# A change to a kernel

A Trainium2 kernel in raw Bass. Each change is traced through the code before it is run; then its result is given, and at the end why.

## The inputs

From the reference program:

~~~python
D_MODEL = 1024
BATCH = 1
SEQ = 256
DEPTH = 1
ATT_Q_HEADS = 8
ATT_KV_HEADS = 2
ATT_HEAD_DIM = 64
WINDOW = 128
ATT_BLOCK = 128
GLA_HEADS = 4
GLA_DK = 64
GLA_DV = 128
GLA_GATE_RANK = 16
GLA_GATE_NORMALIZER = 16.0
GLA_CHUNK = 64
N_EXPERTS = 32
TOP_K = 4
D_EXPERT = 1024
SWIGLU_LIMIT = 7.0
SWIGLU_ALPHA = 1.702
MOE_BLOCK = 128
NORM_EPS = 1e-6
ATT_WIDTH = ATT_Q_HEADS * ATT_HEAD_DIM
ATT_KV_WIDTH = ATT_KV_HEADS * ATT_HEAD_DIM
GLA_K_WIDTH = GLA_HEADS * GLA_DK
GLA_V_WIDTH = GLA_HEADS * GLA_DV
MIX_WIDTH = ATT_WIDTH + GLA_V_WIDTH
IN_SPLITS = (ATT_WIDTH, ATT_KV_WIDTH, ATT_KV_WIDTH, GLA_K_WIDTH, GLA_K_WIDTH, GLA_V_WIDTH, GLA_V_WIDTH, GLA_GATE_RANK)
IN_WIDTH = 2 * ATT_WIDTH + 2 * ATT_KV_WIDTH + 2 * GLA_K_WIDTH + 2 * GLA_V_WIDTH + GLA_GATE_RANK - ATT_WIDTH
D_FF = 2816
A_HEADS = 8
A_HEAD_DIM = 64
A_WIDTH = A_HEADS * A_HEAD_DIM
MOBA_BLOCK = 256
MOBA_TOPK = 3
Q_CHUNK = 64
G_GROUPS = 8
G_CHUNK = 128
G_WIDTH = 512
G_GROUP_DIM = G_WIDTH // G_GROUPS
def setup_inputs(seed=0):
    out = dict(first_inputs(seed))
    for name, value in second_inputs(seed + 1).items():
        if name != "x":
            out[name + "_2"] = value
    return out
def setup_inputs(seed=0):
    import zlib
    import numpy as np
    out = dict(_drawn_inputs(seed))
    spreads = {}
    factors = {'g_post_mix': 4.626,
     'g_post_ffn': 8.0,
     'g_gla_norm': 2.715,
     'sinks': 4.359,
     'b_router': 3.606,
     'b_mlp1': 7.807,
     'b_mlp2': 8.0,
     'ffn1_norm_2': 2.792,
     'mix_norm_2': 2.812,
     'gmlp_ln_g_2': 8.0,
     'gmlp_ln_b_2': 45.82,
     'gmlp_b_s_2': 3.798,
     'b_gate_2': 8.0,
     'ffn2_norm_2': 3.149}
    for name, (base, spread) in spreads.items():
        noise = np.random.default_rng([zlib.crc32(name.encode()), seed]).standard_normal(out[name].shape)
        drawn = base * np.exp(spread * noise) if base else spread * noise
        out[name] = __import__('jax').numpy.asarray(drawn.astype(out[name].dtype))
    for name, factor in factors.items():
        out[name] = (out[name] * factor).astype(out[name].dtype)
    return out
~~~

## The kernel

This version passes the check below. Parts that the changes do not touch are left out, as marked.

~~~python
from contextlib import ExitStack
import concourse.bass as bass
from concourse import mybir
F32 = mybir.dt.float32
U32 = mybir.dt.uint32
I32 = mybir.dt.int32
ALU = mybir.AluOpType
ACT = mybir.ActivationFunctionType
AX = mybir.AxisListType
P = 128
S = 256
D = 1024
TT = S // P
KC = D // P
HALF = 512
# ... lines 16 to 18 left out
GH, DK, DV, RANK = 4, 64, 128, 16
# ... lines 20 to 30 left out
SLOTS = 12
N_ADA = 6 * 4
N_MIX1 = N_ADA + 10 + 4
# ... lines 34 to 38 left out
def build(nc, a, out):
    ctx = ExitStack()
    with ctx:
        sb = lambda name, shape, dt=F32: ctx.enter_context(nc.sbuf_tensor(name, shape, dt))
        sem = lambda name: ctx.enter_context(nc.semaphore(name))
        ring = sb("ring", [P, SLOTS, 2048])
        PS = ctx.enter_context(nc.psum_tensor("PS", [P, 8, HALF], F32))
        X = sb("X", [P, TT, D])
        H = sb("H", [P, TT, D])
        HT = sb("HT", [P, KC, S])
        mod = sb("mod", [P, 6, D])
        gains = sb("gains", [P, 4, D])
# ... lines 51 to 56 left out
        before = sb("before", [P, P])
        ones = sb("ones", [P, P])
        iota = sb("iota", [P, S])
        restart = sb("restart", [P, 2 * S])
        jgrid = sb("jgrid", [1, MAXOVER * E])
        jgrid3 = jgrid[:].rearrange("p (j e) -> p j e", e=E)
        scr = sb("scr", [P, 9440])
        def cut(*shape, at, parts=P, of=None):
            n = 1
            for x in shape:
                n *= x
            v = (scr if of is None else of)[0:parts, at:at + n]
            if len(shape) == 1:
                return v
            names = "abcd"[:len(shape)]
            return v.rearrange(f"p ({' '.join(names)}) -> p {' '.join(names)}",
                               **{c: x for c, x in zip(names[1:], shape[1:])})
        modf = mod[:].rearrange("p a b -> p (a b)")
# ... lines 75 to 78 left out
        gqT = cut(2, S, at=1792)
        gkT = cut(2, S, at=2304)
# ... lines 81 to 87 stand in the diff
        gb = cut(8, at=0, of=vec)
        ggn = cut(DV, at=8, of=vec)
        sinkb = cut(4, 2, at=136, of=vec)
        craw = cut(KC, at=144, of=vec)
# ... lines 92 to 99 left out
        k2 = cut(2, S, at=6608)
        q2 = cut(2, S, at=7120)
# ... lines 102 to 108 stand in the diff
        mixT = HT
        q2T = cut(4, S, at=0)
# ... lines 111 to 114 left out
        sc2 = cut(2, HALF, at=5120)
        PT2 = cut(2, HALF, at=6144)
        attT = cut(4, S, at=7168)
# ... lines 118 to 161 left out
        zeros = cut(HALF, at=1536)
        landed = [sem(f"landed{s}") for s in range(SLOTS)]
        weights_used = sem("weights_used")
        over_landed = [sem(f"over_landed{s}") for s in range(SLOTS)]
# ... lines 166 to 176 stand in the diff
        var_ready = sem("var_ready")
        std_ready = sem("std_ready")
        h_ready = sem("h_ready")
        turn_ps = sem("turn_ps")
        turn_act, turn_dve = sem("turn_act"), sem("turn_dve")
        ev1_dve, ev1_act = sem("ev1_dve"), sem("ev1_act")
# ... lines 183 to 190 left out
        s_oev = [sem("s_oev_a"), sem("s_oev_b")]
        gla_pe, gla_dve, gla_act = sem("gla_pe"), sem("gla_dve"), sem("gla_act")
# ... lines 193 to 219 left out
        w_ada, w_in, w_out = kp(a["w_ada"][0]), kp(a["w_in"][0]), kp(a["w_out"][0])
        slot_k2 = lambda n: ring[:, n % SLOTS, :].rearrange("p (k n) -> p k n", k=2)
        slot_k4 = lambda n: ring[:, n % SLOTS, :].rearrange("p (k n) -> p k n", k=4)
        slot_k8 = lambda n: ring[:, n % SLOTS, :].rearrange("p (k n) -> p k n", k=8)
        two_rows = lambda w, j, c0=0: (slot_k2, w[:, 2 * j:2 * j + 2, c0:c0 + D])
# ... lines 225 to 234 stand in the diff
            gates = [(slot_k4, w_g[:, 4 * j:4 * j + 4, s * HALF:(s + 1) * HALF]) for s in range(4) for j in range(2)]
            return [columns(w_in2, 256 * c) for c in range(10)] + gates + \
# ... lines 237 to 244 left out
        def _(sp):
            def load(n, chunk):
                view, src = chunk
# ... lines 248 to 254 stand in the diff
                if j < 8:
                    half, k = j // 4, j % 4
                    src = a["w_mlp1"][0, bass.ds(e, 1), 2 * k * P:(2 * k + 2) * P, half * D:(half + 1) * D]
                else:
                    k = j - 8
                    src = a["w_mlp2"][0, bass.ds(e, 1), 2 * k * P:(2 * k + 2) * P, :]
                return src.rearrange("e (k p) n -> p (e k) n", p=P)
            with sp.Fori(0, E) as e:
                for j in range(N_MOE):
                    n = C_MOE + j
                    sp.wait_ge(weights_used, e * N_MOE + (n - SLOTS + 1))
                    sp.dma_start(slot_k2(n), expert_chunk(e, j)).then_inc(landed[n % SLOTS], 16)
            sp.wait_ge(r_dve, R_LIST)
            n_over = sp.value_load(listi[0:1, 32:33], min_val=0, max_val=MAXOVER)
            with sp.If(n_over > 0):
                sp.wait_ge(weights_used, C_FFN1)
                sp.sem_inc(over_used, SLOTS)
# ... lines 272 to 303 left out
            for t in range(TT):
                sp.wait_ge(x_ver, 5 * TT + t + 1)
                sp.dma_start(out[0, t * P:(t + 1) * P, :], H[:, t, :]).then_inc(stored, 16)
            sp.wait_ge(stored, 16 * TT)
        @block.gpsimd
        def _(pool):
            steps = [0]
            def step(ins):
# ... lines 312 to 331 stand in the diff
                           allow_small_or_imprecise_dtypes=True))
            pool.wait_ge(consts, steps[0])
            def select(t, pattern, op, fill, base, cm):
# ... lines 335 to 340 stand in the diff
            select(glamask[:], [[1, P]], ALU.is_ge, 0.0, 0, -1)
# ... lines 342 to 358 stand in the diff
            pool.dma_start(lnb, row(a["gmlp_ln_b_2"][0])).then_inc(load_mix2, 16)
            pool.dma_start(bsT, a["gmlp_b_s_2"][0].rearrange("g i -> i g"),
                           allow_slow_non_contiguous=True).then_inc(load_mix2, 16)
# ... lines 362 to 367 stand in the diff
        SCB, TPB, OB = 4, 6, 2
        ATTN = [(qT, kT2, lambda b: b // 2, va, lambda b, par: (b // 2) * HD),
                (q2T, k2T, lambda b: b, v2, lambda b, par: (2 * b + par) * HD)]
        SCORES, PROBT = (sc, sc2), (PT, PT2)
        MASKS = ((causal0, window1), (causal0, causal1))
        @block.tensor
# ... lines 374 to 389 stand in the diff
                    for hf in range(2):
                        for k in range(4):
# ... lines 392 to 396 left out
            def cols_out(n, c0, M, bank, off):
                for k in range(KC):
                    mm = pe.matmul(PS[0:M, bank, off:off + S], slot_k8(n)[:, k, c0:c0 + M], HT[:, k, :],
                                   start=(k == 0), stop=(k == KC - 1))
                return mm
# ... lines 402 to 406 left out
            def two_cols(n, bank):
                arrived(n)
                cols_out(n, 0, P, bank, 0)
                cols_out(n, P, P, bank, S).then_inc(weights_used, 1)
            def two_tiles(n, bank):
                arrived(n)
                rows_out(n, 0, S, 0, bank, 0)
                rows_out(n, 0, S, 1, bank, S).then_inc(weights_used, 1)
# ... lines 415 to 424 left out
            def attention(z, fill):
                q, kk, kb, v, vc = ATTN[z]
                def scores(u):
                    n, par, blks = UNITS[u]
                    W = P * (n + 1)
                    if u >= 2:
                        pe.wait_ge(s_sc[z], u - 1)
                    for i, b in enumerate(blks):
                        mm = pe.matmul(PS[:, SCB + u % 2, i * W:(i + 1) * W],
                                       q[par * HD:(par + 1) * HD, b, n * P:(n + 1) * P],
                                       kk[par * HD:(par + 1) * HD, kb(b), 0:W], start=True, stop=True)
                    mm.then_inc(s_ps[z], 1)
                def turn_probs(u):
                    pe.wait_ge(s_p[z], u + 1)
                    if u >= 2:
                        pe.wait_ge(s_tev[z], u - 1)
                    for i in range(4):
                        mm = pe.transpose(PS[:, TPB + u % 2, i * P:(i + 1) * P],
                                          SCORES[z][:, u % 2, i * P:(i + 1) * P], ident[:])
                    mm.then_inc(s_tps[z], 1)
                def values(u):
                    n, par, blks = UNITS[u]
                    pe.wait_ge(s_tev[z], u + 1)
                    for i, b in enumerate(blks):
                        for kt in range(n + 1):
                            at = (i * (n + 1) + kt) * P
                            mm = pe.matmul(PS[par * HD:(par + 1) * HD, OB + b // 2, (b % 2) * S + n * P:(b % 2) * S + (n + 1) * P],
                                           v[:, kt, vc(b, par):vc(b, par) + HD], PROBT[z][:, u % 2, at:at + P],
                                           start=(kt == 0), stop=(kt == n))
                    mm.then_inc(s_o[z], 1)
                scores(0)
                scores(1)
                for u in range(NU):
                    fill(u)
                    turn_probs(u)
                    if u + 2 < NU:
                        scores(u + 2)
                    values(u)
            pe.wait_ge(c_cols, 2)
# ... lines 464 to 495 stand in the diff
                    for b in range(2):
                        mm = pe.matmul(PS[:, 4 + par, (2 * t + b) * P:(2 * t + b + 1) * P],
# ... lines 498 to 510 stand in the diff
                    for par in range(2):
                        mm = pe.matmul(PS[par * DK:(par + 1) * DK, 0 if c % 2 else 7, (2 * (c // 2) + b) * DV:(2 * (c // 2) + b + 1) * DV],
                                       k2t[r0:r0 + CH, c // 2, b * P + par * DK:b * P + (par + 1) * DK],
# ... lines 514 to 521 stand in the diff
                        pe.matmul(PS[:, 1 + par, (2 * t + b) * DV:(2 * t + b + 1) * DV],
                                  AT0[:, par, 2 * t + b, :], gv[:, t, (2 * b + par) * DV:(2 * b + par + 1) * DV],
                                  start=(t == 0 and b == 0), stop=False, skip_group_check=True)
            pe.wait_ge(gla_dve, G_ST)
            for par in range(2):
                for c in range(1, NCH):
                    r0 = (c % 2) * CH
                    for b in range(2):
                        mm = pe.matmul(PS[r0:r0 + CH, 1 + par, (2 * (c // 2) + b) * DV:(2 * (c // 2) + b + 1) * DV],
                                       q2[par * DK:(par + 1) * DK, b, c * CH:(c + 1) * CH],
# ... lines 532 to 537 stand in the diff
                    mm = pe.transpose(PS[:, 6 + h // 2, (h % 2) * S + t * P:(h % 2) * S + (t + 1) * P],
# ... lines 539 to 544 stand in the diff
            for t in range(TT):
                for k in range(KC):
                    mm = pe.matmul(PS[:, 4, t * E:(t + 1) * E], HT[:, k, t * P:(t + 1) * P], wr[:, k, :],
                                   start=(k == 0), stop=(k == KC - 1))
            mm.then_inc(r_pe, 1)
            pe.wait_ge(r_dve, R_SEL)
            pe.matmul(PS[:, 5, 0:E], before[:], Sel[:, 0, :], start=True, stop=True)
# ... lines 552 to 568 left out
            def expert_pass(s, i):
                def chunk(j):
# ... lines 571 to 625 left out
            def ffn(c0, f):
                def chunk(n, i):
# ... lines 628 to 713 left out
        def _(act):
            count = [0]
            def link(ins):
                count[0] += 1
                ins.then_inc(act_step, 1)
                act.wait_ge(act_step, count[0])
            def norm(stage, src):
                for t in range(TT):
                    act.activation(H[:, t, :], src(t), ACT.Square, accum_out=ss[:, t:t + 1]).then_inc(sq_ready, 1)
                act.wait_ge(var_ready, stage + 1)
                act.activation(ss[:], ss[:], ACT.Sqrt).then_inc(std_ready, 1)
            def turned(stage):
                for t in range(TT):
                    act.wait_ge(turn_ps, 4 * stage + 2 * t + 1)
                    act.activation(HT[:, 0:4, t * P:(t + 1) * P], bank4(4 + 2 * t), ACT.Copy).then_inc(turn_act, 1)
            def bank4(b):
# ... lines 730 to 736 stand in the diff
                    act.wait_ge(s_sc[z], u + 1)
                    if z == 0:
                        act.activation(am[:, u % 2, 3, 0:len(blks)], am[:, u % 2, 3, 0:len(blks)], ACT.Exp)
                    for i in range(len(blks)):
                        p = SCORES[z][:, u % 2, i * W:(i + 1) * W]
                        ins = act.activation(p, p, ACT.Exp, bias=am[:, u % 2, 1, i:i + 1], accum_out=am[:, u % 2, 2, i:i + 1])
                    ins.then_inc(s_exp[z], 1)
                def evac(u):
                    act.wait_ge(s_tps[z], u + 1)
                    if u >= 2:
                        act.wait_ge(s_o[z], u - 1)
                    act.activation(PROBT[z][:, u % 2, :], PS[:, TPB + u % 2, :], ACT.Copy).then_inc(s_tev[z], 1)
# ... lines 749 to 771 stand in the diff
            two = lambda v: v.rearrange("p b c j -> p b (c j)")
            for b in range(2):
# ... lines 774 to 779 left out
            act.activation(q1.rearrange("p b s -> p (b s)"), flat(tmp), ACT.Exp, scale=gn)
# ... lines 781 to 796 stand in the diff
            for b in range(2):
                act.activation(mixT[:, 4 + 2 * b:6 + 2 * b, :], bank2(6 + b), ACT.Copy).then_inc(gla_act, 1)
            psum_row = lambda t: PS[:, 2 * t:2 * t + 2, :].rearrange("p a b -> p (a b)")
            act.wait_ge(weights_used, N_MIX1)
            norm(1, psum_row)
            act.wait_ge(x_ver, TT)
            norm(2, lambda t: X[:, t, :])
# ... lines 804 to 809 left out
            def expert_pass(s, i):
# ... lines 811 to 813 left out
                def hidden(h):
                    act.wait_ge(s.aps[h], i + 1)
                    off = 256 * (1 - h)
                    act.activation(aT[:, h].rearrange("p a b -> p (a b)"), PS[:, 7, off:off + 256], ACT.Copy).then_inc(s.at[h], 1)
# ... lines 818 to 837 left out
            def ffn(c0, f):
                def block_of(b, i=None):
                    plus = lambda n, k: n if i is None else i * k + n
                    act.wait_ge(weights_used, plus(up_chunk(c0, b) + 1, 3 * FFN_UNROLL))
                    if FB * f + b:
                        act.wait_ge(ffn_a, plus(FB * f + b, FFN_UNROLL))
                    act.activation(fs.rearrange("p a b -> p (a b)"), PS[:, 4 + 2 * (b % 2), :], ACT.Silu).then_inc(ffn_sg, 1)
# ... lines 845 to 850 left out
            act.wait_ge(x_ver, 2 * TT)
# ... lines 852 to 854 left out
            act.wait_ge(x_ver, 3 * TT)
            norm(5, lambda t: X[:, t, :])
            turned(3)
            for c in range(2):
                act.wait_ge(weights_used, C_MIX2 + 7 + c)
                act.activation(zu[:, :, c * S:(c + 1) * S], bank2(6 + c), ACT.Gelu_apprx_tanh).then_inc(ev2_act, 1)
# ... lines 861 to 867 stand in the diff
            for b in range(2):
                act.activation(wsT[:, 4 * b:4 * b + 4, :], bank4(4 + b), ACT.Copy).then_inc(m2_act, 1)
            act.wait_ge(m2_pe, 3)
            for b in range(2):
                act.activation(gmT[:, 2 * b:2 * b + 2, :], bank2(4 + b), ACT.Copy).then_inc(m2_act, 1)
# ... lines 873 to 876 left out
            act.wait_ge(x_ver, 4 * TT)
# ... lines 878 to 880 left out
            act.wait_ge(x_ver, 5 * TT)
            norm(7, lambda t: X[:, t, :])
        @block.vector
        def _(dve):
            count = [0]
            def link(ins):
                count[0] += 1
                ins.then_inc(dve_step, 1)
                dve.wait_ge(dve_step, count[0])
            def bank4(b):
                return PS[:, b, :].rearrange("p (k n) -> p k n", k=4)
            def bank2(b):
                return PS[:, b, :].rearrange("p (k n) -> p k n", k=2)
            psum_row = lambda t: PS[:, 2 * t:2 * t + 2, :].rearrange("p a b -> p (a b)")
# ... lines 895 to 899 left out
            def norm(stage, gain, shift=None, done=h_ready):
                deviations(stage)
                for t in range(TT):
                    ins = dve.scalar_tensor_tensor(out=H[:, t, :], in0=X[:, t, :], scalar=ss[:, t:t + 1], in1=gain,
                                                   op0=ALU.mult, op1=ALU.mult)
                    if shift is not None:
                        link(ins)
                        ins = dve.tensor_tensor(H[:, t, :], H[:, t, :], shift, ALU.add)
                    ins.then_inc(done, 1)
            def norm_add(stage, gain):
                deviations(stage)
                for t in range(TT):
                    link(dve.scalar_tensor_tensor(out=H[:, t, :], in0=psum_row(t), scalar=ss[:, t:t + 1], in1=gain,
                                                  op0=ALU.mult, op1=ALU.mult))
                    dve.tensor_tensor(X[:, t, :], X[:, t, :], H[:, t, :], ALU.add).then_inc(x_ver, 1)
            def add(scale):
                for t in range(TT):
                    dve.scalar_tensor_tensor(out=X[:, t, :], in0=psum_row(t), scalar=scale, in1=X[:, t, :],
                                             op0=ALU.mult, op1=ALU.add).then_inc(x_ver, 1)
            def turned(stage):
# ... lines 920 to 928 stand in the diff
                    W, nh = P * (n + 1), len(blks)
                    s3 = SCORES[z][:, u % 2, :].rearrange("p (i w) -> p i w", w=W)
                    mask = MASKS[z][n][:].unsqueeze(1).to_broadcast([P, nh, W])
                    mx, neg, _, sink, _ = [am[:, u % 2, x, 0:nh] for x in range(5)]
                    dve.wait_ge(s_ps[z], u + 1)
                    if u >= 2:
                        dve.wait_ge(s_tps[z], u - 1)
                    link(dve.scalar_tensor_tensor(out=s3, in0=PS[:, SCB + u % 2, :].rearrange("p (i w) -> p i w", w=W),
                                                  scalar=HD ** -0.5, in1=mask, op0=ALU.mult, op1=ALU.add))
                    link(dve.tensor_reduce(mx, s3, AX.X, ALU.max))
                    if z == 0:
                        snk = sinkb[:, blks[0]:blks[0] + nh, par]
                        link(dve.tensor_tensor(mx, mx, snk, ALU.max))
                        dve.tensor_tensor(sink, snk, mx, ALU.subtract)
                    dve.tensor_scalar(neg, mx, -1.0, None, ALU.mult).then_inc(s_sc[z], 1)
                def probs(u):
                    n, par, blks = UNITS[u]
                    W, nh = P * (n + 1), len(blks)
                    _, _, sm, sink, inv = [am[:, u % 2, x, 0:nh] for x in range(5)]
                    s3 = SCORES[z][:, u % 2, :].rearrange("p (i w) -> p i w", w=W)
                    dve.wait_ge(s_exp[z], u + 1)
                    if z == 0:
                        link(dve.tensor_tensor(sm, sm, sink, ALU.add))
                    link(dve.reciprocal(inv, sm))
                    dve.tensor_tensor(s3, s3, inv.unsqueeze(2).to_broadcast([P, nh, W]), ALU.mult).then_inc(s_p[z], 1)
                masked(0)
                masked(1)
                for u in range(NU):
                    probs(u)
# ... lines 958 to 973 stand in the diff
            turned(0)
            for c in range(2):
                dve.wait_ge(weights_used, C_IN1 + 1 + c)
                dve.tensor_copy(qT[:, 2 * c:2 * c + 2, :], bank2(c)).then_inc(ev1_dve, 1)
            dve.wait_ge(weights_used, C_IN1 + 3)
            for g in range(KVH):
# ... lines 980 to 992 stand in the diff
            for b in range(2):
                ins = dve.tensor_scalar(two(bc)[:, b, :], PS[:, 4, b * S:(b + 1) * S], gb[:, b:b + 1], 0.0, ALU.add, ALU.min)
            link(ins)
            link(dve.tensor_tensor(flat(tmp), flat(bc), flat(tmp), ALU.subtract))
            link(dve.tensor_tensor_scan(flat(bc), restart[:], flat(tmp), 0.0, ALU.mult, ALU.add))
# ... lines 998 to 1001 left out
            dve.scalar_tensor_tensor(out=one(q1), in0=one(gqT), scalar=DK ** -0.5, in1=one(q1), op0=ALU.mult, op1=ALU.mult)
            dve.tensor_tensor(one(k1), one(gkT), one(k1), ALU.mult).then_inc(gla_dve, 1)
            dve.tensor_tensor(tmp, part(CH - 1), bc, ALU.subtract).then_inc(gla_dve, 1)
            dve.memset(AT0.rearrange("p a b c -> p (a b c)"), 0.0)
            dve.wait_ge(gla_act, 3)
# ... lines 1007 to 1019 stand in the diff
                for b in range(2):
                    src = PS[:, 0 if c % 2 else 7, (2 * (c // 2) + b) * DV:(2 * (c // 2) + b + 1) * DV]
                    ins = dve.scalar_tensor_tensor(out=st[:, c, b, :], in0=st[:, c - 1, b, :], scalar=dec[:, b, c:c + 1],
                                                   in1=src, op0=ALU.mult, op1=ALU.add)
# ... lines 1024 to 1029 stand in the diff
            link(dve.reciprocal(gst, gst))
            for par in range(2):
                for q in range(4):
                    ins = dve.scalar_tensor_tensor(out=og[:, par, q // 2, q % 2, :], in0=PS[:, 1 + par, q * DV:(q + 1) * DV],
                                                   scalar=gst[:, 4 * par + q:4 * par + q + 1], in1=ggn,
                                                   op0=ALU.mult, op1=ALU.mult)
            link(ins)
            for par in range(2):
# ... lines 1038 to 1044 stand in the diff
            link(dve.tensor_tensor(gains[:, 3, :], gains[:, 3, :], mod[:, 5, :], ALU.mult))
            norm_add(1, gains[:, 1, :])
            norm(2, gains[:, 2, :], mod[:, 3, :])
# ... lines 1048 to 1054 left out
            dve.tensor_scalar(ssum[:, 0:2], top8[:, :, 0], -1.0, None, ALU.mult).then_inc(r_dve, 1)
# ... lines 1056 to 1070 left out
            for k in range(TOPK):
                for t in range(TT):
                    ins = dve.scalar_tensor_tensor(out=G[:, t, :], in0=oh[:, t, k, :], scalar=gat[:, t, k:k + 1],
# ... lines 1074 to 1087 left out
            row = lambda v: v[0:1]
# ... lines 1089 to 1133 left out
            def ffn(c0, f):
                def block_of(b, i=None):
                    need = FB * f + b + 1
                    dve.wait_ge(ffn_sg, need if i is None else i * FFN_UNROLL + need)
                    dve.tensor_tensor(fa[:, b % 2].rearrange("p a b -> p (a b)"), fs.rearrange("p a b -> p (a b)"),
                                      PS[:, 5 + 2 * (b % 2), :], ALU.mult).then_inc(ffn_a, 1)
# ... lines 1140 to 1143 left out
                for b in FFN_TAIL:
                    block_of(b)
# ... lines 1146 to 1156 stand in the diff
                dve.tensor_copy(dst[:, 2 * (c % 2):2 * (c % 2) + 2, :], bank2(c)).then_inc(ev2_dve, 1)
            for c in (4, 5):
                dve.wait_ge(weights_used, C_MIX2 + 1 + c)
                dve.tensor_copy(v2[:, :, (c - 4) * S:(c - 3) * S], bank2(c)).then_inc(ev2_dve, 1)
            attention(1, lambda u: None)
# ... lines 1162 to 1169 left out
            dve.tensor_scalar(lnv[:, :, 7], lnv[:, :, 7], EPS, None, ALU.add).then_inc(m2_dve, 1)
# ... lines 1171 to 1174 left out
            for v, op in ((lng, ALU.mult), (lnb, ALU.add)):
                ins = dve.tensor_tensor(zv, zv, v.unsqueeze(1).to_broadcast([P, TT, GW]), op)
# ... lines 1177 to 1180 left out
            for g in range(GG):
                src = PS[:, 6 + g // 4, (g % 4) * P:(g % 4 + 1) * P].rearrange("p (t d) -> p t d", t=TT)
                cols = slice(g * HD, (g + 1) * HD)
                ins = dve.scalar_tensor_tensor(out=gm[:, :, cols], in0=src, scalar=bsT[:, g:g + 1], in1=zu[:, :, cols],
                                               op0=ALU.add, op1=ALU.mult)
            ins.then_inc(m2_dve, 1)
            for s in range(4):
                dve.wait_ge(weights_used, C_GATE2 + 2 * s + 2)
                b = bgate[:, s * HALF:(s + 1) * HALF].unsqueeze(1).to_broadcast([P, TT, HALF])
                dve.tensor_tensor(gt[:, s], PS[:, 2 * (s % 2):2 * (s % 2) + 2, :], b, ALU.add).then_inc(g2_dve, 1)
# ... lines 1191 to 1195 left out
            dve.wait_ge(weights_used, C_BR2 + 2)
            for t in range(TT):
                ins = dve.tensor_tensor(Hn(t), wide_row(0, t), gate_of(0, t), ALU.mult)
            dve.wait_ge(weights_used, C_BR2 + 4)
            for t in range(TT):
                ins = dve.tensor_tensor(gate_of(1, t), wide_row(4, t), gate_of(1, t), ALU.mult)
            link(ins)
            for t in range(TT):
                dve.tensor_tensor(Hn(t), Hn(t), gate_of(1, t), ALU.add).then_inc(h_ready, 1)
            turned(4)
# ... lines 1206 to 1217 stand in the diff
M2_LN, M2_GM = 2, 3
M2_WST, M2_GMT = 3, 5
_INS = ["x", "c", "w_ada", "b_ada", "g_pre_mix", "g_post_mix", "g_pre_ffn", "g_post_ffn", "w_in", "w_gla_gate_up",
        "b_gla_gate", "g_gla_norm", "sinks", "w_out", "w_router", "b_router", "w_mlp1", "b_mlp1", "w_mlp2", "b_mlp2",
        "ffn1_norm_2", "ffn1_w_gate_2", "ffn1_w_up_2", "ffn1_w_down_2", "mix_norm_2", "w_in_2", "gmlp_ln_g_2",
# ... lines 1223 to 1238 left out
~~~

## The check

Each version is built for the chip and then run in the instruction-level simulator with its race detector on. The run must end, and the outputs must be finite and agree with the reference within bounds. A version can fail by a data race, a semaphore race, a deadlock, NaN or inf, wrong values, a read of memory that it has not written, or a refusal by the build. The simulator fills memory that was never written with NaN and refuses most reads of bytes that still belong to an earlier tile. The race detector takes semaphore waits and drains, with what follows from them, as order. Queue order serves between TensorE's matmuls and transposes, except in the row-tile case below; on another engine it does not order a compute instruction's write after an earlier compute instruction's read, whatever the distance. It also counts as data races, when nothing orders them, two engines on one PSUM bank and 32-partition quadrant, reads included; two matmuls from different row tiles of one tiling mode into one bank and quadrant; and two Pool instructions in which different Q7 cores both read or both write the same 16 partitions, the cores being counted from each operand's start partition. A wait on an engine's compute instruction covers its earlier compute instructions. Most reads of SBUF or PSUM bytes last written under another tensor's name are refused, padding included.

## Change 1, to the kernel above

~~~diff
--- before.py
+++ after.py
@@ -81,7 +81,9 @@
         gaT = cut(S, at=2816)[0:RANK, :]
         gup = cut(2 * P, at=3072)[0:RANK, :]
         cT = cut(KC, at=3328)
-        cb = cut(KC, P, at=3336)
+        cb = cut(KC, 32, at=3336)
+        pick = cut(2, P, at=3592)
+        apart = cut(HALF, at=3848)
         gv = cut(TT, GH * DV, at=0, of=Hf)
         gg = cut(TT, GH * DV, at=1024, of=Hf)
         vec = sb("vec", [P, 256])
@@ -102,7 +104,7 @@
         st = cut(3, 2, DV, at=7632)
         k2t = cut(TT, 2 * P, at=8400)
         AT0 = cut(2, 4, P, at=0)
-        og = cut(2, TT, 2, DV, at=3336)
+        og = cut(2, TT, 2, DV, at=1024)
         sc = cut(2, HALF, at=5584)
         PT = cut(2, HALF, at=6608)
         am = cut(2, 5, 4, at=9400)
@@ -166,11 +168,14 @@
         over_used = sem("over_used")
         load_x, load_c, load_small = sem("load_x"), sem("load_c"), sem("load_small")
         load_bada, load_gains, load_gains2 = sem("load_bada"), sem("load_gains"), sem("load_gains2")
+        load_bada2, load_gains1, load_gains3 = sem("load_bada2"), sem("load_gains1"), sem("load_gains3")
         load_moe, load_mix2 = sem("load_moe"), sem("load_mix2")
         consts = sem("consts")
         dve_step = sem("dve_step")
         act_step = sem("act_step")
         c_cols = sem("c_cols")
+        ada_sb = sem("ada_sb")
+        ada_ps = sem("ada_ps")
         ada_ev = sem("ada_ev")
         x_ver = sem("x_ver")
         sq_ready = sem("sq_ready")
@@ -225,10 +230,13 @@
         columns = lambda w, c0, n=256: (slot_k8, w[:, :, c0:c0 + n])
         def chunks_mix1():
             ada = lambda m: [two_rows(w_ada, j, m * D) for j in range(4)]
-            win = [columns(w_in, 256 * c) for c in range(9)] + [columns(w_in, 2304, RANK)]
+            win = [columns(w_in, 256 * c) for c in range(5)] + [columns(w_in, 2304, RANK)] + \
+                [columns(w_in, 256 * c) for c in range(5, 9)]
             return ada(0) + ada(1) + win + ada(2) + ada(3) + ada(4) + ada(5) + \
                 [two_rows(w_out, j) for j in range(4)]
         C_IN1, C_OUT1 = 8, N_MIX1 - 4
+        ADA_CHUNK = (0, 4, 18, 22, 26, 30)
+        ADA_BANKS = ((1, 2), (3, 5), (3, 2), (3, 2), (3, 2), (3, 0))
         def chunks_mix2():
             w_in2, w_g, w_o = kp(a["w_in_2"][0]), kp(a["w_gate_2"][0]), kp(a["w_out_2"][0])
             wa, wg = kp(a["w_branch_attn_2"][0]), kp(a["w_branch_gmlp_2"][0])
@@ -248,7 +256,6 @@
                 if n >= SLOTS:
                     sp.wait_ge(weights_used, n - SLOTS + 1)
                 sp.dma_start(view(n)[:, :, 0:src.shape[2]], src).then_inc(landed[n % SLOTS], 16)
-            sp.dma_start(X[:], a["x"][0].rearrange("(t p) n -> p t n", p=P)).then_inc(load_x, 16)
             for n, c in enumerate(chunks_mix1()):
                 load(n, c)
             def expert_chunk(e, j):
@@ -312,20 +319,15 @@
                 ins.then_inc(consts, 1)
                 steps[0] += 1
             row = lambda v: v.partition_broadcast(P)
-            pool.dma_start(craw, a["c"].rearrange("o (k p) -> p (o k)", p=P),
-                           allow_slow_non_contiguous=True).then_inc(load_c, 16)
-            for m in range(6):
-                pool.dma_start(mod[:, m, :], row(a["b_ada"][0, m * D:(m + 1) * D])).then_inc(load_bada, 16)
-            for m, g in enumerate(("g_pre_mix", "g_post_mix", "g_pre_ffn", "g_post_ffn")):
-                pool.dma_start(gains[:, m, :], row(a[g][0])).then_inc(load_gains, 16)
             pool.dma_start(gb[:, 0:2], a["b_gla_gate"].rearrange("o (k p) -> p (o k)", p=P),
                            allow_slow_non_contiguous=True).then_inc(load_small, 16)
             pool.dma_start(ggn, row(a["g_gla_norm"][0])).then_inc(load_small, 16)
             pool.dma_start(vec[:, 136:144], row(a["sinks"][0])).then_inc(load_small, 16)
             pool.dma_start(brt, row(a["b_router"][0])).then_inc(load_small, 16)
             pool.dma_start(gup, a["w_gla_gate_up"][0]).then_inc(load_small, 16)
+            step(pool.memset(pick, 0.0))
             for m, v in ((ident, 0.0), (causal0, 0.0), (window1, 0.0), (causal1, 0.0), (glamask, 1.0),
-                         (before, 1.0), (ones, 1.0), (restart, 1.0)):
+                         (before, 1.0), (restart, 1.0)):
                 step(pool.memset(m[:], v))
             step(pool.iota(iota[:], [[1, S]], base=0, channel_multiplier=0, allow_small_or_imprecise_dtypes=True))
             step(pool.iota(jgrid[:], [[1, MAXOVER], [0, E]], base=0, channel_multiplier=0,
@@ -335,6 +337,8 @@
                 step(pool.affine_select(out=t, in_=t, compare_op=op, fill=fill, base=base,
                                         pattern=pattern, channel_multiplier=cm))
             select(ident[:], [[-1, P]], ALU.not_equal, 1.0, 0, 1)
+            for h in range(2):
+                select(pick[:, h, :], [[0, P]], ALU.not_equal, 1.0, -32 * h, 1)
             select(causal0[:], [[-1, P]], ALU.is_ge, NEG, 0, 1)
             select(window1[:], [[-1, S]], ALU.is_ge, NEG, P, 1)
             select(causal1[:], [[-1, S]], ALU.is_ge, NEG, P, 1)
@@ -342,17 +346,23 @@
             select(before[:], [[1, P]], ALU.is_gt, 0.0, 0, -1)
             pool.wait_ge(consts, steps[0])
             select(window1[:], [[1, S]], ALU.is_gt, NEG, 0, -1)
+            for h in range(2):
+                select(pick[:, h, :], [[0, P]], ALU.not_equal, 1.0, -(64 + 32 * h), 1)
             select(glamask[:, CH:P], [[0, CH]], ALU.is_ge, 0.0, -CH, 1)
             step(pool.memset(restart[:].rearrange("p (c j) -> p c j", j=CH)[:, :, 0:1], 0.0))
             assert steps[0] == N_CONST
-            pool.wait_ge(weights_used, N_MIX1)
+            pool.wait_ge(weights_used, 8)
+            for m in range(2, 6):
+                pool.dma_start(mod[:, m, :], row(a["b_ada"][0, m * D:(m + 1) * D])).then_inc(load_bada2, 16)
+            for m, g in ((1, "g_post_mix"), (2, "g_pre_ffn"), (3, "g_post_ffn")):
+                pool.dma_start(gains[:, m, :], row(a[g][0])).then_inc(load_gains1, 16)
+            pool.wait_ge(gla_pe, 6)
             pool.dma_start(wr, kp(a["w_router"][0])).then_inc(load_moe, 16)
             pool.dma_start(b1, a["b_mlp1"][0]).then_inc(load_moe, 16)
             pool.dma_start(b2, a["b_mlp2"][0]).then_inc(load_moe, 16)
-            pool.wait_ge(x_ver, 2 * TT)
-            for m, g in enumerate(("ffn1_norm_2", "mix_norm_2", "ffn2_norm_2")):
+            pool.wait_ge(h_ready, 2 * TT)
+            for m, g in ((1, "ffn1_norm_2"), (2, "mix_norm_2")):
                 pool.dma_start(gains[:, m, :], row(a[g][0])).then_inc(load_gains2, 16)
-            pool.dma_start(gains[:, 3, :], row(a["final_norm_2"])).then_inc(load_gains2, 16)
             pool.dma_start(wsr, a["gmlp_w_s_2"][0].rearrange("g i j -> i g j")).then_inc(load_mix2, 16)
             pool.dma_start(bgate, row(a["b_gate_2"][0])).then_inc(load_mix2, 16)
             pool.dma_start(lng, row(a["gmlp_ln_g_2"][0])).then_inc(load_mix2, 16)
@@ -362,6 +372,10 @@
             pool.wait_ge(load_mix2, 5 * 16)
             pool.affine_select(out=wsr, in_=wsr, compare_op=ALU.is_ge, fill=0.0, base=0,
                                pattern=[[0, GG], [-1, P]], channel_multiplier=1).then_inc(m2_pool, 1)
+            pool.wait_ge(x_ver, 3 * TT)
+            for m, g in ((3, "ffn2_norm_2"), (0, "final_norm_2")):
+                src = a[g][0] if m == 3 else a[g]
+                pool.dma_start(gains[:, m, :], row(src)).then_inc(load_gains3, 16)
         UNITS = [(0, 0, (0, 1, 2, 3)), (0, 1, (0, 1, 2, 3)),
                  (1, 0, (0, 1)), (1, 0, (2, 3)), (1, 1, (0, 1)), (1, 1, (2, 3))]
         NU = len(UNITS)
@@ -374,16 +388,20 @@
         def _(pe):
             def arrived(n):
                 pe.wait_ge(landed[n % SLOTS], 16 * (n // SLOTS + 1))
-            def ada_part(m, n0):
-                if m:
-                    pe.wait_ge(ada_ev, m)
+            def ada_part(m, bank):
                 for j in range(4):
-                    arrived(n0 + j)
+                    n = ADA_CHUNK[m] + j
+                    arrived(n)
                     for k in range(2):
                         for h in range(2):
-                            mm = pe.matmul(PS[:, h, :], cb[:, 2 * j + k, :], slot_k2(n0 + j)[:, k, h * HALF:(h + 1) * HALF],
-                                           start=(j == 0 and k == 0), stop=(j == 3 and k == 1))
+                            g = 32 * (2 * k + h)
+                            mm = pe.matmul(PS[g:g + 32, bank, :], cb[:, 2 * j + k, :],
+                                           slot_k2(n)[:, k, h * HALF:(h + 1) * HALF], start=(j == 0), stop=(j == 3))
                     mm.then_inc(weights_used, 1)
+            def ada_sum(m, banks):
+                pe.wait_ge(ada_sb, m + 1)
+                for h in range(2):
+                    pe.matmul(PS[:, banks[h], :], pick[:, h, :], apart, start=True, stop=True).then_inc(ada_ps, 1)
             def turn(stage):
                 for t in range(TT):
                     pe.wait_ge(h_ready, TT * stage + t + 1)
@@ -464,32 +482,39 @@
             ada_part(0, 0)
             ada_part(1, 4)
             pe.wait_ge(consts, N_CONST)
+            ada_sum(0, ADA_BANKS[0])
+            ada_sum(1, ADA_BANKS[1])
             turn(0)
+            pe.wait_ge(ada_ev, 4)
             two_cols(C_IN1 + 0, 0)
             two_cols(C_IN1 + 1, 1)
             arrived(C_IN1 + 2)
-            pe.wait_ge(ada_ev, 2)
             cols_out(C_IN1 + 2, 0, P, 2, 0)
             rows_out(C_IN1 + 2, P, P, 0, 2, S)
             rows_out(C_IN1 + 2, P, P, 1, 2, S + P).then_inc(weights_used, 1)
-            two_cols(C_IN1 + 3, 3)
-            two_cols(C_IN1 + 4, 4)
-            two_tiles(C_IN1 + 5, 5)
-            two_tiles(C_IN1 + 6, 6)
-            two_tiles(C_IN1 + 7, 7)
-            pe.wait_ge(ev1_dve, 1)
-            two_tiles(C_IN1 + 8, 0)
-            arrived(C_IN1 + 9)
-            pe.wait_ge(ev1_dve, 2)
-            cols_out(C_IN1 + 9, 0, RANK, 1, 0).then_inc(weights_used, 1)
+            pe.wait_ge(ev1_dve, 3)
+            def project(u):
+                if u == 2:
+                    pe.wait_ge(ev1_dve, 4)
+                    arrived(C_IN1 + 5)
+                    cols_out(C_IN1 + 5, 0, RANK, 0, 0).then_inc(weights_used, 1)
+                elif u < 2:
+                    two_cols(C_IN1 + 3 + u, u)
+                else:
+                    if u < 5:
+                        pe.wait_ge(ev1_dve, u + 2)
+                    else:
+                        pe.wait_ge(ev1_act, u - 4)
+                    two_tiles(C_IN1 + 3 + u, u % 2)
+            attention(0, project)
+            project(6)
+            pe.wait_ge(load_small, 5 * 16)
             pe.wait_ge(ev1_dve, 6)
-            pe.wait_ge(ev1_act, 4)
-            attention(0, lambda u: ada_part(2 + u // 2, 18 + 4 * (u // 2)) if u in (0, 2, 4) else None)
-            pe.wait_ge(load_small, 5 * 16)
+            pe.wait_ge(s_oev[0], 2)
             for b in range(2):
                 mm = pe.matmul(PS[:, 4, b * S:(b + 1) * S], gup[:, b * P:(b + 1) * P], gaT, start=True, stop=True)
             mm.then_inc(gla_pe, 1)
-            ada_part(5, 30)
+            ada_part(2, 3)
             pe.wait_ge(gla_dve, G_QK)
             for t in range(TT):
                 for par in range(2):
@@ -498,13 +523,20 @@
                                        k1[par * DK:(par + 1) * DK, b, t * P:(t + 1) * P],
                                        q1[par * DK:(par + 1) * DK, b, t * P:(t + 1) * P], start=True, stop=True)
             mm.then_inc(gla_pe, 1)
+            ada_sum(2, ADA_BANKS[2])
+            pe.wait_ge(ada_ev, 5)
+            ada_part(3, 3)
             pe.wait_ge(gla_dve, G_K2)
             for t in range(TT):
                 for b in range(2):
                     mm = pe.transpose(PS[:, 6, (2 * t + b) * P:(2 * t + b + 1) * P], k2[:, b, t * P:(t + 1) * P], ident[:])
             mm.then_inc(gla_pe, 1)
+            pe.wait_ge(ada_ev, 6)
+            ada_sum(3, ADA_BANKS[3])
+            pe.wait_ge(ada_ev, 7)
+            ada_part(4, 3)
             pe.wait_ge(gla_act, A_K2T)
-            pe.wait_ge(ada_ev, 6)
+            pe.wait_ge(ev1_act, 4)
             for c in range(NCH - 1):
                 r0 = (c % 2) * CH
                 for b in range(2):
@@ -514,8 +546,10 @@
                                        gv[r0:r0 + CH, c // 2, (2 * b + par) * DV:(2 * b + par + 1) * DV],
                                        start=True, stop=True)
             mm.then_inc(gla_pe, 1)
+            pe.wait_ge(ada_ev, 8)
+            ada_sum(4, ADA_BANKS[4])
             pe.wait_ge(gla_dve, G_AT)
-            pe.wait_ge(s_oev[0], 2)
+            pe.wait_ge(ada_ev, 10)
             for par in range(2):
                 for t in range(TT):
                     for b in range(2):
@@ -532,6 +566,8 @@
                                        st[par * DK:(par + 1) * DK, c - 1, b, :],
                                        start=False, stop=(c == NCH - 1), skip_group_check=True)
             mm.then_inc(gla_pe, 1)
+            ada_part(5, 3)
+            ada_sum(5, ADA_BANKS[5])
             pe.wait_ge(gla_dve, G_OG)
             for h in range(GH):
                 for t in range(TT):
@@ -539,6 +575,7 @@
                                       og[:, h % 2, t, h // 2, :], ident[:])
             mm.then_inc(gla_pe, 1)
             pe.wait_ge(gla_act, A_MIXT)
+            pe.wait_ge(ada_ev, 12)
             wide(C_OUT1, 4, mixT, 0)
             turn(1)
             pe.wait_ge(load_moe, 3 * 16)
@@ -730,7 +767,7 @@
                 return PS[:, b, :].rearrange("p (k n) -> p k n", k=4)
             def bank2(b):
                 return PS[:, b, :].rearrange("p (k n) -> p k n", k=2)
-            def attention(z, dst):
+            def attention(z, dst, fill):
                 def exps(u):
                     n, par, blks = UNITS[u]
                     W = P * (n + 1)
@@ -749,23 +786,42 @@
                 exps(0)
                 for u in range(1, NU):
                     exps(u)
+                    if u - 1 in (3, 4):
+                        fill(u - 1)
                     evac(u - 1)
                 evac(NU - 1)
+                fill(5)
                 act.wait_ge(s_o[z], NU)
+                fill(6)
                 for b in range(2):
                     act.activation(dst[:, 2 * b:2 * b + 2, :], bank2(OB + b), ACT.Copy).then_inc(s_oev[z], 1)
+            def ada(m, bank):
+                act.wait_ge(weights_used, ADA_CHUNK[m] + 4)
+                if m:
+                    act.wait_ge(ada_ps, 2 * m)
+                act.activation(apart, PS[:, bank, :], ACT.Copy).then_inc(ada_sb, 1)
+            row = lambda v: v.partition_broadcast(P)
+            act.dma_start(craw, a["c"].rearrange("o (k p) -> p (o k)", p=P),
+                          allow_slow_non_contiguous=True).then_inc(load_c, 16)
+            act.dma_start(X[:], a["x"][0].rearrange("(t p) n -> p t n", p=P)).then_inc(load_x, 16)
+            for m in range(2):
+                act.dma_start(mod[:, m, :], row(a["b_ada"][0, m * D:(m + 1) * D])).then_inc(load_bada, 16)
+            act.dma_start(gains[:, 0, :], row(a["g_pre_mix"][0])).then_inc(load_gains, 16)
             act.wait_ge(load_c, 16)
             act.activation(cT, craw, ACT.Silu).then_inc(c_cols, 1)
+            ada(0, 0)
+            ada(1, 4)
             act.wait_ge(load_x, 16)
             norm(0, lambda t: X[:, t, :])
             turned(0)
-            for c in range(2):
-                act.wait_ge(weights_used, C_IN1 + 6 + c)
-                act.activation(gv[:, :, c * S:(c + 1) * S], bank2(5 + c), ACT.Copy).then_inc(ev1_act, 1)
-            for c in range(2):
-                act.wait_ge(weights_used, C_IN1 + 8 + c)
-                act.activation(gg[:, :, c * S:(c + 1) * S], bank2((7, 0)[c]), ACT.Silu).then_inc(ev1_act, 1)
-            attention(0, mixT)
+            def project(u):
+                act.wait_ge(weights_used, C_IN1 + 4 + u)
+                c = (u - 3) % 2
+                if u in (3, 4):
+                    act.activation(gv[:, :, c * S:(c + 1) * S], bank2(u % 2), ACT.Copy).then_inc(ev1_act, 1)
+                elif u in (5, 6):
+                    act.activation(gg[:, :, c * S:(c + 1) * S], bank2(u % 2), ACT.Silu).then_inc(ev1_act, 1)
+            attention(0, mixT, project)
             act.wait_ge(gla_pe, 1)
             act.wait_ge(load_small, 5 * 16)
             flat = lambda v: v.rearrange("p b c j -> p (b c j)")
@@ -781,16 +837,20 @@
             act.activation(k1.rearrange("p b s -> p (b s)"), flat(tmp), ACT.Exp, scale=-gn).then_inc(gla_act, 1)
             act.activation(q2.rearrange("p b s -> p (b s)"), flat(bc), ACT.Exp, scale=gn)
             act.activation(dec, bc[:, :, :, CH - 1], ACT.Exp, scale=gn).then_inc(gla_act, 1)
+            ada(2, 3)
             act.wait_ge(gla_dve, 3)
             act.activation(k2.rearrange("p b s -> p (b s)"), flat(tmp), ACT.Exp, scale=gn).then_inc(gla_act, 1)
+            ada(3, 3)
             act.wait_ge(gla_pe, 3)
             act.activation(k2t.rearrange("p t c -> p (t c)"), PS[:, 6, :], ACT.Copy).then_inc(gla_act, 1)
+            ada(4, 3)
             act.wait_ge(gla_pe, 5)
             for par in range(2):
                 for q in range(4):
                     ins = act.activation(og[:, par, q // 2, q % 2, :], PS[:, 1 + par, q * DV:(q + 1) * DV], ACT.Square,
                                          accum_out=gst[:, 4 * par + q:4 * par + q + 1])
             ins.then_inc(gla_act, 1)
+            ada(5, 3)
             act.wait_ge(gla_dve, G_VAR)
             act.activation(gst, gst, ACT.Sqrt).then_inc(gla_act, 1)
             act.wait_ge(gla_pe, 6)
@@ -861,7 +921,7 @@
             for c in range(2):
                 act.wait_ge(weights_used, C_MIX2 + 9 + c)
                 act.activation(zv[:, :, c * S:(c + 1) * S], bank2(c), ACT.Gelu_apprx_tanh).then_inc(ev2_act, 1)
-            attention(1, attT)
+            attention(1, attT, lambda u: None)
             act.wait_ge(m2_dve, 1)
             act.activation(lnv[:, :, 7], lnv[:, :, 7], ACT.Sqrt).then_inc(m2_act, 1)
             act.wait_ge(m2_pe, 1)
@@ -920,9 +980,11 @@
                 for t in range(TT):
                     dve.wait_ge(turn_ps, 4 * stage + 2 * t + 2)
                     dve.tensor_copy(HT[:, 4:8, t * P:(t + 1) * P], bank4(5 + 2 * t)).then_inc(turn_dve, 1)
-            def ada(m, chunk):
-                dve.wait_ge(weights_used, chunk + 4)
-                dve.tensor_tensor(mod[:, m, :], psum_row(0), mod[:, m, :], ALU.add).then_inc(ada_ev, 1)
+            def ada(m):
+                for h in range(2):
+                    dve.wait_ge(ada_ps, 2 * m + h + 1)
+                    half = mod[:, m, h * HALF:(h + 1) * HALF]
+                    dve.tensor_tensor(half, PS[:, ADA_BANKS[m][h], :], half, ALU.add).then_inc(ada_ev, 1)
             def attention(z, fill):
                 def masked(u):
                     n, par, blks = UNITS[u]
@@ -958,16 +1020,16 @@
                     if u + 2 < NU:
                         masked(u + 2)
                     fill(u)
-            dve.wait_ge(consts, N_CONST)
+            link(dve.memset(ones[:], 1.0))
             dve.wait_ge(c_cols, 1)
             for k in range(KC):
-                ins = dve.tensor_scalar(cb[:, k, :], ones[:], cT[:, k:k + 1], None, ALU.mult)
+                ins = dve.tensor_scalar(cb[:, k, :], ones[:, 0:32], cT[:, k:k + 1], None, ALU.mult)
             ins.then_inc(c_cols, 1)
-            dve.wait_ge(load_bada, 6 * 16)
-            dve.wait_ge(load_gains, 4 * 16)
-            ada(0, 0)
-            ada(1, 4)
-            dve.wait_ge(ada_ev, 2)
+            dve.wait_ge(load_bada, 2 * 16)
+            dve.wait_ge(load_gains, 16)
+            ada(0)
+            ada(1)
+            dve.wait_ge(ada_ev, 4)
             link(dve.scalar_tensor_tensor(out=gains[:, 0, :], in0=mod[:, 1, :], scalar=1.0, in1=gains[:, 0, :],
                                           op0=ALU.add, op1=ALU.mult))
             norm(0, gains[:, 0, :], mod[:, 0, :])
@@ -980,13 +1042,16 @@
                 for half in range(2):
                     dve.tensor_copy(kT2[half * HD:(half + 1) * HD, g, :], PS[g * HD:(g + 1) * HD, 2, 0:S])
             dve.tensor_copy(va, PS[:, 2, S:2 * S].rearrange("p (t n) -> p t n", t=TT)).then_inc(ev1_dve, 1)
-            for c, dst in ((3, gqT), (4, gkT)):
-                dve.wait_ge(weights_used, C_IN1 + 1 + c)
-                dve.tensor_copy(dst, bank2(c)).then_inc(ev1_dve, 1)
-            dve.wait_ge(weights_used, C_IN1 + 10)
-            dve.tensor_copy(gaT, PS[0:RANK, 1, 0:S]).then_inc(ev1_dve, 1)
             dve.wait_ge(load_small, 5 * 16)
-            attention(0, lambda u: ada(2 + u // 2, 18 + 4 * (u // 2)) if u in (0, 2, 4) else None)
+            dve.wait_ge(consts, N_CONST)
+            def project(u):
+                if u < 3:
+                    dve.wait_ge(weights_used, C_IN1 + 4 + u)
+                if u < 2:
+                    dve.tensor_copy((gqT, gkT)[u], bank2(u)).then_inc(ev1_dve, 1)
+                elif u == 2:
+                    dve.tensor_copy(gaT, PS[0:RANK, 0, 0:S]).then_inc(ev1_dve, 1)
+            attention(0, project)
             flat = lambda v: v.rearrange("p b c j -> p (b c j)")
             two = lambda v: v.rearrange("p b c j -> p b (c j)")
             dve.wait_ge(gla_act, 1)
@@ -1007,13 +1072,15 @@
             dve.scalar_tensor_tensor(out=one(q2), in0=one(gqT), scalar=DK ** -0.5, in1=one(q2), op0=ALU.mult, op1=ALU.mult)
             dve.wait_ge(gla_act, 4)
             dve.tensor_tensor(one(k2), one(gkT), one(k2), ALU.mult).then_inc(gla_dve, 1)
-            ada(5, 30)
+            dve.wait_ge(load_bada2, 4 * 16)
+            ada(2)
             dve.wait_ge(gla_dve, G_K2)
             dve.wait_ge(gla_pe, 2)
             mask = glamask[:].bitcast(U32).unsqueeze(1).to_broadcast([P, 4, P])
             for par in range(2):
                 ins = dve.copy_predicated(AT0[:, par], mask, bank4(4 + par))
             ins.then_inc(gla_dve, 1)
+            ada(3)
             dve.wait_ge(gla_pe, 4)
             link(dve.tensor_copy(st[:, 0].rearrange("p a b -> p (a b)"), PS[:, 7, 0:2 * DV]))
             for c in (1, 2):
@@ -1024,6 +1091,7 @@
                 if c == 1:
                     link(ins)
             ins.then_inc(gla_dve, 1)
+            ada(4)
             dve.wait_ge(gla_act, 6)
             dve.tensor_scalar(gst, gst, 1.0 / DV, EPS, ALU.mult, ALU.add).then_inc(gla_dve, 1)
             dve.wait_ge(gla_act, 7)
@@ -1038,7 +1106,9 @@
                 gate = gg.rearrange("p t (b a v) -> p a t b v", a=2, b=2)[:, par]
                 ins = dve.tensor_tensor(og[:, par], og[:, par], gate, ALU.mult)
             ins.then_inc(gla_dve, 1)
-            dve.wait_ge(ada_ev, 6)
+            ada(5)
+            dve.wait_ge(ada_ev, 12)
+            dve.wait_ge(load_gains1, 3 * 16)
             dve.tensor_tensor(gains[:, 1, :], gains[:, 1, :], mod[:, 2, :], ALU.mult)
             dve.scalar_tensor_tensor(out=gains[:, 2, :], in0=mod[:, 4, :], scalar=1.0, in1=gains[:, 2, :],
                                      op0=ALU.add, op1=ALU.mult)
@@ -1146,11 +1216,11 @@
                 dve.wait_ge(weights_used, c0 + 3 * FB)
                 add(0.5)
             dve.memset(zeros, 0.0)
-            dve.wait_ge(load_gains2, 4 * 16)
-            norm(4, gains[:, 0, :])
+            dve.wait_ge(load_gains2, 2 * 16)
+            norm(4, gains[:, 1, :])
             turned(2)
             ffn(C_FFN1, 0)
-            norm(5, gains[:, 1, :])
+            norm(5, gains[:, 2, :])
             turned(3)
             for c, dst in enumerate((q2T, q2T, k2T, k2T)):
                 dve.wait_ge(weights_used, C_MIX2 + 1 + c)
@@ -1206,12 +1276,13 @@
             dve.wait_ge(weights_used, C_OUT2 + 4)
             add(1.0)
             dve.memset(zeros, 0.0)
-            norm(6, gains[:, 2, :])
+            dve.wait_ge(load_gains3, 2 * 16)
+            norm(6, gains[:, 3, :])
             turned(5)
             ffn(C_FFN2, 1)
-            norm(7, gains[:, 3, :], done=x_ver)
+            norm(7, gains[:, 0, :], done=x_ver)
     return nc
-N_CONST = 19
+N_CONST = 23
 G_QK, G_K2, G_AT, G_ST, G_VAR, G_OG = 2, 4, 5, 6, 7, 8
 A_K2T, A_MIXT = 5, 9
 R_SEL, R_RANK, R_LIST = 2, 3, 4
~~~

### Trace

1. Hunks in order.
- Scratch: `cb` shrinks to [8,32] at 3336..3592; `pick` 3592..3848 and `apart` 3848..4360 are new; `og` moves to 1024..2048.
- Semaphores: `load_bada2`, `load_gains1`, `load_gains3`, `ada_sb`, `ada_ps`.
- Chunks: the RANK chunk becomes 13, w_in columns 5..8 become 14..17; `ADA_CHUNK` and `ADA_BANKS` added. The X load leaves sync.
- Pool: early loads leave, `pick` is built, `ones` leaves; later loads get new waits and gains rows.
- PE: `ada_part` uses four column tiles of one bank; `ada_sum` is new; projections move inside attention; ada 2..5 spread over GLA.
- ACT: issues five loads, copies partials to `apart`, takes fills in attention.
- DVE: memsets `ones`, evacuates ada by halves, changes gains rows. `N_CONST` 23.

2. Ada arithmetic. g = 32*(2k+h): (k,h) = (0,0),(0,1),(1,0),(1,1) give 0, 32, 64, 96. Each lhsT is [128,32], so K=128 and the output is a legal 32-column tile. `start=(j == 0)` opens four groups in one bank. Does one start clear another's bits? The Trainium skill (PSUM) puts the zero region at bank × written quadrants, so the four are independent. All use one row tile, K=128, so the row-tile rule is not met. All 128 partitions are written before ACT copies the bank.

3. `pick`: memset 0, then a fill of 1 where p-32h=0, later where p-64-32h=0. h=0 holds rows 0 and 64; h=1 rows 32 and 96. That sums k=0 and k=1 of one h and broadcasts to 128 outputs. Pool order: memset, `wait_ge(consts, steps[0])`, first select, second wait, second select. Each rewrite has a wait.
Count: 8 memsets + 2 iotas + 8 selects = 18; window1, two picks, glamask = 22; restart memset 23. It matches `N_CONST = 23`.

4. `ones` now comes from `link(dve.memset(ones[:], 1.0))`, waited on before `cb` reads it. `cb` finishes with `c_cols` 2, which PE waits for. PE waits `consts` before `pick` and `ident`; DVE waits `consts` before the attention masks. X, `craw`, mod 0..1 and gains 0 come through ACT's queue: waits are load_c 16, load_x 16, load_bada 32 and load_gains 16, each the full total.

5. Start phase. ACT `ada(0,0)` waits weights_used 4 and reads bank 0; `ada(1,4)` waits 8 and ada_ps 2, so `apart` is rewritten only after both pick matmuls of m=0. PE `ada_sum(0)` writes banks 1, 2 after ada_sb 1; `ada_sum(1)` writes 3, 5 after ada_sb 2. DVE reads them at ada_ps 1,2,3,4. `turn(0)` writes banks 4..7: bank 4's reader is covered by ada_sb 2, bank 5's by h_ready, which follows ada_ev 4. `two_cols` into 0 and 1 follows `wait_ge(ada_ev, 4)`.

6. Fills in attention. Counts: after project(u), weights_used = 12+u. u=0 chunk 11 bank 0; u=1 chunk 12 bank 1; u=2 RANK chunk 13 bank 0 after ev1_dve 4; u=3 chunk 14 bank 1 after ev1_dve 5; u=4 chunk 15 bank 0 after ev1_dve 6; u=5 chunk 16 bank 1 after ev1_act 1; u=6 chunk 17 bank 0 after ev1_act 2. The readers use `bank2(u % 2)` and wait for C_IN1+4+u: the same numbers. Every bank 0/1 reader is waited for before the next write. gv takes w_in columns from 1280, gg from 1792; these match the splits.

7. Can the fills deadlock? DVE fill(0) follows masked(2), which needs s_ps 3 and s_tps 1 from PE trip 0; PE trip 2 needs it. DVE fill(1) follows masked(3), from PE trip 1; PE trip 3 needs it. DVE fill(2) follows masked(4), from trip 2; trip 4 needs it.
ACT fill(3) follows exps(4), whose scores(4) issue in trip 2, and waits for PE project(3), which needs values(2) and so evac(2), earlier on ACT. ACT fill(4) follows exps(5), scores from trip 3, and waits for project(4), behind values(3), hence evac(3), again earlier. project(5) needs only ACT fill(3). ACT fill(6) waits for project(6), after PE's values(5). No cycle.

8. GLA, PE banks. ada_part(2) writes bank 3 after s_oev 2, the attention evacuation. ada_sum(2) writes 3 after ada_sb 3, and 2, also freed by s_oev. ada_ev 5 frees bank 3 for ada_part(3); ada_ev 6 frees bank 2 for ada_sum(3); 7 frees 3 for ada_part(4); 8 frees 2 for ada_sum(4). ada_ev 10 precedes the AT matmuls into 1 and 2. Bank 1's last ACT read is ev1_act 3, under the wait for 4, which also frees bank 0 for the states. ada_sum(5) uses 3 and 0; bank 0's state reader lies before G_ST=6. ada_ev 12 precedes `wide` into 0..3.

9. GLA as a three-engine cycle. ACT `ada(2)` needs ada_part(2), issued before PE's G_QK wait. DVE ada(2) needs gla_act 4, k2's Exp, which on ACT precedes ada(3). ada_part(3) needs ada_ev 5, then the k2 transposes give gla_pe 3. ada_sum(3) gets ada_sb 4 from ACT ada(3), whose own waits are weights_used 26 and ada_ps 6. DVE ada(3) follows copy_predicated, needing gla_pe 2, already issued. ACT k2t then ada(4) follows gla_pe 3. States give gla_pe 4, DVE finishes st, then ada(4); ada_sum(4) was issued without needing st. ACT squares need gla_pe 5, then ada(5) needs ada_part(5), issued right after. DVE ada(5) follows G_OG; ada_sum(5) precedes PE's wait for G_OG. It closes.

10. Scratch. Does `og` at 1024..2048 meet gqT at 1792? gqT's last printed reader is q2's multiply, before G_K2=4; the ACT squares wait gla_pe 5, after it. AT0 ends at 1024. Do tmp, bc, q1, k1 meet `apart`? Their offsets are left out; the original ran ada_part(5), reading `cb` over 3336..4360, alongside those writes, so that span was free then. `apart` and `pick` lie inside it, and og has left it.

11. Late loads. `gla_pe` 6 covers all earlier PE reads, and through G_OG and ada_sb the scratch work of DVE and ACT, before wr, b1, b2 land. `h_ready` 4 is the end of norm(2), past the last printed reads of gains 1 and 2 and of mod 3. Gains 3 is still needed by norm_add(3) and is reloaded only at x_ver 6; gains 0 too. norm(4..7) take rows 1,2,3,0, matching the loads, with waits of 32 and 32.
wsr, bgate, lng, lnb and bsT now land during MoE rather than after it. Their addresses are left out; if they lie in mod, its last printed reader is norm(2). Nothing printed shows a clash.

12. Weighing. No printed fault remains. The riskiest new access is the repeated rewrite of bank 3 and `apart`, closed by `act.wait_ge(ada_ps, 2 * m)` and the ada_ev waits 5 to 10. The residual doubt is the earlier mix2 load over unprinted MoE buffers. The forecast is that the version passes.

Verdict before the run: it passes the check (chance of passing: 77 in 100).

### Result

The version passed the check.

## Why change 1 passed

A near version failed with a data race:

~~~text
RaceCondition: Single-core race (core 0)
WRITE(scr) without proper synchronization with prior op READ(scr) which is PE instruction #378, but this WRITE is only synchronized with PE instructions through #376.
Prior Instruction I-1168 :  PE Matmult out=[dt.float32@PS_set+132608:[[4096, 32], [1, 512]]] in=[dt.float32@ring_set+12800:[[24576, 128], [1, 512]], dt.float32@scr_set+3336:[[9440, 128], [1, 32]]] start_tensor_calc=True stop_tensor_calc=False tile_size=(128, 32) tile_position=(0, 32) 
[cut]
~~~

From that version to this one:

~~~diff
--- before.py
+++ after.py
@@ -105,5 +105,5 @@
         k2t = cut(TT, 2 * P, at=8400)
         AT0 = cut(2, 4, P, at=0)
-        og = cut(2, TT, 2, DV, at=3336)
+        og = cut(2, TT, 2, DV, at=1024)
         sc = cut(2, HALF, at=5584)
         PT = cut(2, HALF, at=6608)
~~~

The easiest break was `og` over `cb`. The change moves `ada_part(5, 3)` behind the matmuls that give `gla_pe` 5. ACT waits only `act.wait_ge(gla_pe, 5)` before its Square writes into `og`, so those writes and the reads of `cb` are unordered. `og = cut(2, TT, 2, DV, at=1024)` puts it at 1024..2048, clear of `cb` (3336..3592), `pick` and `apart` (to 4360).

The near version differs only in `at=3336`. Its message names PE #378 reading `scr_set+3336`, with PE order known only through #376. The output, 132608 = 32 × 4096 + 1536, is bank 3 at partition 32. The ring offset 12800 = 6 × 2048 + 512 is slot 6, which fits chunks 18 and 30. The writer is not named; the moved `og` makes it likely the Square, and the read likely chunk 30 of `ada_part(5, 3)`.

In the kernel before the change `og` also stood at 3336, but `ada_part(5, 30)` was issued before the matmuls of `gla_pe` 2, so the wait for 5 covered it. At 1024, `gqT`'s last printed reader precedes `G_K2`, which PE awaits before `gla_pe` 5. The deciding rule is from the check and message: a wait on an engine's compute instruction covers its earlier compute instructions, not later ones.

On a chip. No chip run of this version is shown, and a pass in the simulator leaves that open.

The trace in hindsight. The forecast was right. Step 10 decided it, with "og has left it", but did not say that ACT's wait for `gla_pe` 5 leaves `ada_part(5, 3)`'s reads of `cb` uncovered; step 12 ranked bank 3 and `apart` as riskiest instead.

Step 7 is false in "project(5) needs only ACT fill(3)". Its explicit wait is `ev1_act` 1, but it also needs chunk 16 landed and stands behind values(4), which needs evac(4), behind ACT fill(4). No cycle follows.

Steps 10 and 11 rested on left-out offsets and addresses (`tmp`, `bc`, `wsr`, `bgate`, the MoE buffers). The pass settles those doubts for the simulator's check. The count of 23 and the `ada_ev` values 5 to 12 recount correctly.

To carry over. When a change moves a block of matmuls later on TensorE, list the scratch it reads and check each other engine's write there: a wait on a count raised before the moved block no longer covers its reads, so the buffers must be disjoint or the wait later.
